# LayerNorm row scaling split between the Scalar and Vector engines, FFN gate spreading moved after the loop, and the first column product after a norm reordered

A Trainium2 kernel in raw Bass, reviewed for correctness before it was run.

## The reference

~~~python
import math
import jax, jax.numpy as jnp
from jax import lax
import numpy as np
D_MODEL = 1024
BATCH = 1
SEQ = 256
DEPTH = 2
N_MIXERS = 2
N_DIFF_LAYERS = (DEPTH + 1) // 2
N_NSA_LAYERS = DEPTH // 2
DEEPNORM_ALPHA = (2 * DEPTH) ** 0.25
DEEPNORM_BETA = (8 * DEPTH) ** -0.25
LN_EPS = 1e-5
RMS_EPS = 1e-5
NEG_INF = -1e30
FORCED_SCORE = 1e6
DIFF_HEADS = 8
DIFF_HEAD_DIM = 64
DIFF_V_DIM = 2 * DIFF_HEAD_DIM
DIFF_Q_BLOCK = 128
NSA_HEADS = 16
NSA_GROUPS = 4
NSA_HEAD_DIM = 64
NSA_CMP_LEN = 32
NSA_CMP_STRIDE = 16
NSA_CMP_HIDDEN = 128
NSA_SLC_LEN = 64
NSA_SLC_TOPK = 16
NSA_WINDOW = 512
NSA_Q_BLOCK = 64
FFN_HIDDEN = -(-8 * D_MODEL // (3 * 256)) * 256
kernel_name = 'hybrid_diffattn_nsa_deepnorm_adaln'
def layer_norm(x, g, b):
    xf = x.astype(jnp.float32)
    mu = jnp.mean(xf, axis=-1, keepdims=True)
    var = jnp.mean(jnp.square(xf - mu), axis=-1, keepdims=True)
    return ((xf - mu) * lax.rsqrt(var + LN_EPS) * g.astype(jnp.float32) + b.astype(jnp.float32)).astype(x.dtype)
def rms_norm(x, g):
    xf = x.astype(jnp.float32)
    y = xf * lax.rsqrt(jnp.mean(jnp.square(xf), axis=-1, keepdims=True) + RMS_EPS)
    return (y * g.astype(jnp.float32)).astype(x.dtype)
def alibi_slopes(n_heads):
    return 2.0 ** (-8.0 * jnp.arange(1, n_heads + 1, dtype=jnp.float32) / n_heads)
def masked_softmax(s, mask):
    p = jax.nn.softmax(jnp.where(mask, s, NEG_INF), axis=-1)
    return jnp.where(mask, p, 0.0)
def diff_attention(h, w_in, w_out, lam_q1, lam_k1, lam_q2, lam_k2, subln_g, layer_idx):
    B, T, _ = h.shape
    H, dh = DIFF_HEADS, DIFF_HEAD_DIM
    q, k, v = jnp.split(h @ w_in, 3, axis=-1)
    q = q.reshape(B, T, H, 2, dh)
    k = k.reshape(B, T, H, 2, dh)
    v = v.reshape(B, T, H, DIFF_V_DIM)
    lam_init = 0.8 - 0.6 * math.exp(-0.3 * layer_idx)
    f32 = jnp.float32
    lam = (jnp.exp(jnp.sum(lam_q1.astype(f32) * lam_k1.astype(f32)))
           - jnp.exp(jnp.sum(lam_q2.astype(f32) * lam_k2.astype(f32))) + lam_init)
    slopes = alibi_slopes(H)[:, None, None, None]
    scale = dh ** -0.5
    outs = []
    for qb in range(T // DIFF_Q_BLOCK):
        start = qb * DIFF_Q_BLOCK
        end = start + DIFF_Q_BLOCK
        qi = q[:, start:end]
        kj = k[:, :end]
        vj = v[:, :end]
        dist = (jnp.arange(start, end)[:, None] - jnp.arange(end)[None, :]).astype(f32)
        s = jnp.einsum('bqhcd,bkhcd->bhcqk', qi, kj).astype(f32) * scale - slopes * dist
        p = masked_softmax(s, dist >= 0)
        a = p[:, :, 0] - lam * p[:, :, 1]
        outs.append(jnp.einsum('bhqk,bkhe->bqhe', a.astype(vj.dtype), vj))
    o = jnp.concatenate(outs, axis=1)
    o = rms_norm(o, subln_g) * (1.0 - lam_init)
    return o.reshape(B, T, H * DIFF_V_DIM) @ w_out
def compress_blocks(x, win_idx, pos, w1, w2):
    B, _, G, d = x.shape
    n_cmp, L = win_idx.shape
    blk = x[:, win_idx] + pos[:, None, :]
    blk = blk.transpose(0, 1, 3, 2, 4).reshape(B, n_cmp, G, L * d)
    return jax.nn.gelu(blk @ w1) @ w2
def cmp_to_slc_weights(n_cmp, n_slc):
    c_start = jnp.arange(n_cmp) * NSA_CMP_STRIDE
    s_start = jnp.arange(n_slc) * NSA_SLC_LEN
    ov = (jnp.minimum(c_start[:, None] + NSA_CMP_LEN, s_start[None, :] + NSA_SLC_LEN)
          - jnp.maximum(c_start[:, None], s_start[None, :]))
    return jnp.clip(ov, 0).astype(jnp.float32) / NSA_CMP_LEN
def nsa_attention(h, w_in, cmp_pos_k, cmp_pos_v, cmp_k_w1, cmp_k_w2, cmp_v_w1, cmp_v_w2, w_out):
    B, T, _ = h.shape
    H, G, d = NSA_HEADS, NSA_GROUPS, NSA_HEAD_DIM
    hpg = H // G
    QB, W, LS = NSA_Q_BLOCK, NSA_WINDOW, NSA_SLC_LEN
    f32 = jnp.float32
    sizes = [H * d] + [G * d] * 6 + [H * 3]
    parts = jnp.split(h @ w_in, np.cumsum(sizes)[:-1].tolist(), axis=-1)
    q = parts[0].reshape(B, T, G, hpg, d)
    k_c, v_c, k_s, v_s, k_w, v_w = [p.reshape(B, T, G, d) for p in parts[1:7]]
    gates = jax.nn.sigmoid(parts[7].astype(f32)).astype(h.dtype).reshape(B, T, G, hpg, 3)
    n_cmp = (T - NSA_CMP_LEN) // NSA_CMP_STRIDE + 1
    n_slc = T // LS
    k_sel = min(NSA_SLC_TOPK, n_slc)
    win_idx = jnp.arange(n_cmp)[:, None] * NSA_CMP_STRIDE + jnp.arange(NSA_CMP_LEN)[None, :]
    kc = compress_blocks(k_c, win_idx, cmp_pos_k, cmp_k_w1, cmp_k_w2)
    vc = compress_blocks(v_c, win_idx, cmp_pos_v, cmp_v_w1, cmp_v_w2)
    kpos_c = win_idx[:, -1]
    overlap = cmp_to_slc_weights(n_cmp, n_slc)
    ksb = k_s.reshape(B, n_slc, LS, G, d).transpose(0, 3, 1, 2, 4)
    vsb = v_s.reshape(B, n_slc, LS, G, d).transpose(0, 3, 1, 2, 4)
    kw_pad = jnp.pad(k_w, ((0, 0), (W, 0), (0, 0), (0, 0)))
    vw_pad = jnp.pad(v_w, ((0, 0), (W, 0), (0, 0), (0, 0)))
    slopes = alibi_slopes(H).reshape(G, hpg)
    scale = d ** -0.5
    b_ix = jnp.arange(B)[:, None, None, None]
    g_ix = jnp.arange(G)[None, :, None, None]
    blk_ids = jnp.arange(n_slc)
    def one_block(qb):
        start = qb * QB
        qi = lax.dynamic_slice_in_dim(q, start, QB, axis=1)
        gi = lax.dynamic_slice_in_dim(gates, start, QB, axis=1)
        qpos = start + jnp.arange(QB)
        dist_c = (qpos[:, None] - kpos_c[None, :]).astype(f32)
        s_c = (jnp.einsum('bqghd,bngd->bghqn', qi, kc).astype(f32) * scale
               - slopes[:, :, None, None] * dist_c)
        p_c = masked_softmax(s_c, dist_c >= 0)
        o_c = jnp.einsum('bghqn,bngd->bqghd', p_c.astype(vc.dtype), vc)
        imp = jnp.einsum('bghqn,nj->bgqj', p_c, overlap)
        q_blk = qpos // LS
        forced = ((blk_ids[None, :] == 0) | (blk_ids[None, :] == q_blk[:, None])
                  | (blk_ids[None, :] == q_blk[:, None] - 1))
        causal_blk = blk_ids[None, :] * LS <= qpos[:, None]
        imp = jnp.where(causal_blk, jnp.where(forced, FORCED_SCORE, imp), NEG_INF)
        _, top_idx = lax.top_k(imp, k_sel)
        ksel = ksb[b_ix, g_ix, top_idx]
        vsel = vsb[b_ix, g_ix, top_idx].reshape(B, G, QB, k_sel * LS, d)
        kpos_s = top_idx[..., None] * LS + jnp.arange(LS)
        dist_s = (qpos[None, None, :, None, None] - kpos_s).astype(f32).reshape(B, G, 1, QB, k_sel * LS)
        s_s = (jnp.einsum('bqghd,bgqkld->bghqkl', qi, ksel).astype(f32).reshape(B, G, hpg, QB, k_sel * LS)
               * scale - slopes[None, :, :, None, None] * dist_s)
        p_s = masked_softmax(s_s, dist_s >= 0)
        o_s = jnp.einsum('bghqm,bgqmd->bqghd', p_s.astype(vsel.dtype), vsel)
        kw = lax.dynamic_slice_in_dim(kw_pad, start, W + QB, axis=1)
        vw = lax.dynamic_slice_in_dim(vw_pad, start, W + QB, axis=1)
        kpos_w = start - W + jnp.arange(W + QB)
        dist_w = qpos[:, None] - kpos_w[None, :]
        mask_w = (dist_w >= 0) & (dist_w < W) & (kpos_w[None, :] >= 0)
        s_w = (jnp.einsum('bqghd,bkgd->bghqk', qi, kw).astype(f32) * scale
               - slopes[:, :, None, None] * dist_w.astype(f32))
        p_w = masked_softmax(s_w, mask_w)
        o_w = jnp.einsum('bghqk,bkgd->bqghd', p_w.astype(vw.dtype), vw)
        o = gi[..., 0:1] * o_c + gi[..., 1:2] * o_s + gi[..., 2:3] * o_w
        return o.reshape(B, QB, H * d)
    o = lax.map(one_block, jnp.arange(T // QB))
    o = o.transpose(1, 0, 2, 3).reshape(B, T, H * d)
    return o @ w_out
def swiglu(h, w_gu, w_down):
    g, u = jnp.split(h @ w_gu, 2, axis=-1)
    return (jax.nn.silu(g) * u) @ w_down
def setup_inputs(seed: int = 0) -> dict:
    key = jax.random.key(seed)
    ks = iter(jax.random.split(key, 32))
    f32 = jnp.float32
    def nrm(shape, scale):
        return jax.random.normal(next(ks), shape, f32) * scale
    D, beta = D_MODEL, DEEPNORM_BETA
    Hd, dh = DIFF_HEADS, DIFF_HEAD_DIM
    Hn, G, d = NSA_HEADS, NSA_GROUPS, NSA_HEAD_DIM
    Lc = NSA_CMP_LEN
    x = nrm((BATCH, SEQ, D), 1.0)
    c = nrm((BATCH, D), 1.0)
    diff_w_in = jnp.concatenate([nrm((N_DIFF_LAYERS, D, 2 * Hd * dh), D ** -0.5),
                                 nrm((N_DIFF_LAYERS, D, 2 * Hd * dh), D ** -0.5),
                                 nrm((N_DIFF_LAYERS, D, Hd * DIFF_V_DIM), beta * D ** -0.5)], axis=-1)
    diff_w_out = nrm((N_DIFF_LAYERS, Hd * DIFF_V_DIM, D), beta * (Hd * DIFF_V_DIM) ** -0.5)
    diff_lam_q1 = nrm((N_DIFF_LAYERS, dh), 0.1)
    diff_lam_k1 = nrm((N_DIFF_LAYERS, dh), 0.1)
    diff_lam_q2 = nrm((N_DIFF_LAYERS, dh), 0.1)
    diff_lam_k2 = nrm((N_DIFF_LAYERS, dh), 0.1)
    diff_subln_g = 1.0 + nrm((N_DIFF_LAYERS, DIFF_V_DIM), 0.02)
    col_scale = jnp.concatenate([jnp.ones((Hn * d,), f32)]
                                + [jnp.full((G * d,), s, f32) for s in (1.0, beta, 1.0, beta, 1.0, beta)]
                                + [jnp.ones((Hn * 3,), f32)])
    nsa_w_in = nrm((N_NSA_LAYERS, D, col_scale.shape[0]), D ** -0.5) * col_scale
    nsa_cmp_pos_k = nrm((N_NSA_LAYERS, Lc, d), 0.1)
    nsa_cmp_pos_v = nrm((N_NSA_LAYERS, Lc, d), 0.1)
    nsa_cmp_k_w1 = nrm((N_NSA_LAYERS, Lc * d, NSA_CMP_HIDDEN), (Lc * d) ** -0.5)
    nsa_cmp_k_w2 = nrm((N_NSA_LAYERS, NSA_CMP_HIDDEN, d), NSA_CMP_HIDDEN ** -0.5)
    nsa_cmp_v_w1 = nrm((N_NSA_LAYERS, Lc * d, NSA_CMP_HIDDEN), (Lc * d) ** -0.5)
    nsa_cmp_v_w2 = nrm((N_NSA_LAYERS, NSA_CMP_HIDDEN, d), NSA_CMP_HIDDEN ** -0.5)
    nsa_w_out = nrm((N_NSA_LAYERS, Hn * d, D), beta * (Hn * d) ** -0.5)
    ada_w = nrm((DEPTH, D, 6 * D), 0.1 * D ** -0.5)
    ada_b = nrm((DEPTH, 6 * D), 0.01)
    ln_mix_g = 1.0 + nrm((DEPTH, D), 0.02)
    ln_mix_b = nrm((DEPTH, D), 0.02)
    ln_ffn_g = 1.0 + nrm((DEPTH, D), 0.02)
    ln_ffn_b = nrm((DEPTH, D), 0.02)
    ffn_w_gu = nrm((DEPTH, D, 2 * FFN_HIDDEN), beta * D ** -0.5)
    ffn_w_down = nrm((DEPTH, FFN_HIDDEN, D), beta * FFN_HIDDEN ** -0.5)
    return {'x': x, 'c': c,
            'diff_w_in': diff_w_in, 'diff_w_out': diff_w_out,
            'diff_lam_q1': diff_lam_q1, 'diff_lam_k1': diff_lam_k1,
            'diff_lam_q2': diff_lam_q2, 'diff_lam_k2': diff_lam_k2, 'diff_subln_g': diff_subln_g,
            'nsa_w_in': nsa_w_in, 'nsa_cmp_pos_k': nsa_cmp_pos_k, 'nsa_cmp_pos_v': nsa_cmp_pos_v,
            'nsa_cmp_k_w1': nsa_cmp_k_w1, 'nsa_cmp_k_w2': nsa_cmp_k_w2,
            'nsa_cmp_v_w1': nsa_cmp_v_w1, 'nsa_cmp_v_w2': nsa_cmp_v_w2, 'nsa_w_out': nsa_w_out,
            'ada_w': ada_w, 'ada_b': ada_b,
            'ln_mix_g': ln_mix_g, 'ln_mix_b': ln_mix_b, 'ln_ffn_g': ln_ffn_g, 'ln_ffn_b': ln_ffn_b,
            'ffn_w_gu': ffn_w_gu, 'ffn_w_down': ffn_w_down}
def reference(x, c, diff_w_in, diff_w_out, diff_lam_q1, diff_lam_k1, diff_lam_q2, diff_lam_k2,
              diff_subln_g, nsa_w_in, nsa_cmp_pos_k, nsa_cmp_pos_v, nsa_cmp_k_w1, nsa_cmp_k_w2,
              nsa_cmp_v_w1, nsa_cmp_v_w2, nsa_w_out, ada_w, ada_b, ln_mix_g, ln_mix_b,
              ln_ffn_g, ln_ffn_b, ffn_w_gu, ffn_w_down):
    for i in range(DEPTH):
        mod = jax.nn.silu(c) @ ada_w[i] + ada_b[i]
        sh_a, sc_a, g_a, sh_f, sc_f, g_f = jnp.split(mod[:, None, :], 6, axis=-1)
        h = x * (1.0 + sc_a) + sh_a
        j = i // N_MIXERS
        if i % N_MIXERS == 0:
            y = diff_attention(h, diff_w_in[j], diff_w_out[j], diff_lam_q1[j], diff_lam_k1[j],
                               diff_lam_q2[j], diff_lam_k2[j], diff_subln_g[j], i)
        else:
            y = nsa_attention(h, nsa_w_in[j], nsa_cmp_pos_k[j], nsa_cmp_pos_v[j], nsa_cmp_k_w1[j],
                              nsa_cmp_k_w2[j], nsa_cmp_v_w1[j], nsa_cmp_v_w2[j], nsa_w_out[j])
        x = layer_norm(DEEPNORM_ALPHA * x + (1.0 + g_a) * y, ln_mix_g[i], ln_mix_b[i])
        h = x * (1.0 + sc_f) + sh_f
        x = layer_norm(DEEPNORM_ALPHA * x + (1.0 + g_f) * swiglu(h, ffn_w_gu[i], ffn_w_down[i]),
                       ln_ffn_g[i], ln_ffn_b[i])
    return x
_drawn_inputs = setup_inputs
def setup_inputs(seed=0):
    import zlib
    import numpy as np
    out = dict(_drawn_inputs(seed))
    spreads = {}
    factors = {'diff_lam_q1': 200.0,
     'diff_lam_k1': 2.861,
     'diff_lam_k2': 107.744,
     'diff_subln_g': 21.66,
     'nsa_cmp_pos_k': 8.0,
     'nsa_cmp_pos_v': 6.264,
     'nsa_cmp_k_w1': 6.555,
     'nsa_cmp_k_w2': 6.728,
     'ada_b': 4.253}
    for name, (base, spread) in spreads.items():
        noise = np.random.default_rng([zlib.crc32(name.encode()), seed]).standard_normal(out[name].shape)
        drawn = base * np.exp(spread * noise) if base else spread * noise
        out[name] = __import__('jax').numpy.asarray(drawn.astype(out[name].dtype))
    for name, factor in factors.items():
        out[name] = (out[name] * factor).astype(out[name].dtype)
    return out
~~~

## The kernel before

This version passed the check below.

Parts that the change does not touch are left out, as marked.

~~~python
from contextlib import ExitStack
import concourse.bass as bass
from concourse import mybir
F32 = mybir.dt.float32
F32R = mybir.dt.float32r
ALU = mybir.AluOpType
ACT = mybir.ActivationFunctionType
AX = mybir.AxisListType
P = 128
D = 1024
T = 256
KT = D // P
QT = T // P
HID = 2816
HT = HID // P
HEADS = 8
TILES = 8
N_CMP = 15
BANK = 512
ALPHA = 4.0 ** 0.25
LN_EPS = 1e-5
RMS_EPS = 1e-5
SCALE = 0.125
LAM_INIT = 0.8 - 0.6
FAR_BELOW = -3.0e38
C_HEAD = 0
C_FFN = (8, 40)
C_NSA = 30
C_Q = 36
N_COL = 62
R_V, R_OUT, R_DOWN = 0, (8, 38), (16, 46)
N_ROW = 68
SIDE_W1 = 72
COL_RING, ROW_RING, SIDE_RING = 3, 3, 4
COL_SPLIT, ROW_SPLIT = 2, 3
FFN_SLOTS = 6
LOOP_TILES = 6
GROUP_BESIDE_NORM = {0: 6, 1: 8, 2: 11}
LAST = 3
def side(e):
    return 8 * e if 8 * e < SIDE_W1 else 8 * e + 4
def decoder(nc, col_w, row_w, side_w, ada_bias, cols, xT, x_nat, ln_rows, lam, subln, gate_w, pos, w2, consts, out):
    ctx = ExitStack()
    with ctx:
        def sb(name, shape, dt=F32):
            return ctx.enter_context(nc.sbuf_tensor(name, shape, dt))
        def sem(name):
            return ctx.enter_context(nc.semaphore(name))
# ... lines 49 to 69 left out
        c_rep = sb("c_rep", [P, KT, 32])
        zeros = sb("zeros", [P, P], F32R)
        modcol = sb("modcol", [P, 12, KT])
        fold = sb("fold", [P, 4, 2, KT])
        gate_sb = sb("gate_sb", [P, QT * 48])
        gate_wsb = sb("gate_wsb", [P, KT, 48])
        pos_sb = sb("pos_sb", [P, 2, 16])
        w2_sb = sb("w2_sb", [P, 192])
        gel = sb("gel", [P, 2, 4, 16])
        kcb = sb("kcb", [P, 2, 2, 16])
        sc = sb("sc", [P, 512])
        sml = sb("sml", [P, 8, 40])
        stats = sb("stats", [P, QT, 24])
        silu_sb8 = sb("silu_c_cols", [P, KT])
        lam_t = sb("lam_t", [P, 5])
        lam_sums, lam_exps, neg_lam = lam_t[:, 0:2], lam_t[:, 2:4], lam_t[:, 4:5]
        half = sb("half", [P, 1])
        og = sb("og", [P, 8, 64])
        ident = consts_sb[:, 0:128]
        dist = consts_sb[:, 128:512]
        dist_c = consts_sb[:, 512:1024]
        own_half = consts_sb[:, 1024:1026]
        gate_row = scratch[:, 0:1024]
        silu_sb = scratch[:, 1024:1536].rearrange("p (s n) -> p s n", s=2)
        hid_sb = scratch[:, 1536:2048].rearrange("p (s n) -> p s n", s=2)
# ... lines 95 to 112 left out
        psum = ctx.enter_context(nc.psum_tensor("psum", [P, 8 * BANK], F32))
# ... lines 114 to 124 left out
        row_hi_made, row_lo_made, row_used = sem("row_hi_made"), sem("row_lo_made"), sem("row_used")
        side_used, modrow_made, modT_done, modcol_made = (sem(n) for n in ("side_used", "modrow_made", "modT_done", "modcol_made"))
        gate_spread, gate_made = sem("gate_spread"), sem("gate_made")
        fold_made = sem("fold_made")
        aff_dve, aff_act, h_hi_made, h_made = (sem(n) for n in ("aff_dve", "aff_act", "h_hi_made", "h_made"))
        v_act, v_dve = sem("v_act"), sem("v_dve")
        lam_ready, lam_sum, lam_exp = sem("lam_ready"), sem("lam_sum"), sem("lam_exp")
        qk_made, scored, biased, bias_ready, max_made, exp_made, mixed = (
            sem(n) for n in ("qk_made", "scored", "biased", "bias_ready", "max_made", "exp_made", "mixed"))
        at_done, at_act, pv_done, squared, ms_made, rstd_made, o_made, ot_done, o_hi_made, o_lo_made = (
            sem(n) for n in ("at_done", "at_act", "pv_done", "squared", "ms_made", "rstd_made", "o_made",
                             "ot_done", "o_hi_made", "o_lo_made"))
        y_done, y_read, z_made, var_made, ln_rstd, xn_made, xt_done, x_updated, x_scaled = (
            sem(n) for n in ("y_done", "y_read", "z_made", "var_made", "ln_rstd", "xn_made", "xt_done", "x_updated", "x_scaled"))
        silu_made, hid_made, act_hi_made, act_lo_made = (sem(n) for n in ("silu_made", "hid_made", "act_hi_made", "act_lo_made"))
        gates_done, gates_exp, gates_made = sem("gates_done"), sem("gates_exp"), sem("gates_made")
        kv_evac, swapped, blk_made = sem("kv_evac"), sem("swapped"), sem("blk_made")
        last_rows = sem("last_rows")
        cmp_zeroed, gelu_made, gel_spread, w2_done, cmp_evac = (
            sem(n) for n in ("cmp_zeroed", "gelu_made", "gel_spread", "w2_done", "cmp_evac"))
        c_scored, c_biased, c_exp, c_made, c_tr, c_evac, c_out, c_added = (
            sem(n) for n in ("c_scored", "c_biased", "c_exp", "c_made", "c_tr", "c_evac", "c_out", "c_added"))
        vcp_made = sem("vcp_made")
        first_scored = sem("first_scored")
        dve_done = sem("dve_done")
        pool_done = sem("pool_done")
# ... lines 151 to 162 left out
        def _(sp):
# ... lines 164 to 175 left out
            def load_side(*chunks):
                for c in chunks:
                    for e in range(12):
                        if c == side(e):
                            if e >= 2:
                                sp.wait_ge(modrow_made, e - 1)
                            sp.dma_start(bias_rows[:, e % 2, :], ada_bias[e, :, :]).then_inc(bias_loaded[e % 2], 16)
                    if c >= SIDE_RING:
# ... lines 184 to 211 left out
            for layer in range(2):
# ... lines 213 to 238 left out
                load_row(r0 + 20)
                sp.wait_ge(x_updated, 4 * layer + 2)
                load_ln_rows(2 * layer + 1)
                if layer == 0:
# ... lines 243 to 245 left out
                if layer == 0:
# ... lines 247 to 262 left out
                    load_side(*range(side(9) + 4, side(10) + 8))
            sp.wait_ge(x_updated, 7)
            sp.dma_start(out[0, :, :], x_sb[:, 0, :]).then_inc(out_stored, 16)
            sp.wait_ge(last_rows, 1)
            sp.dma_start(out[1, :, :], x_sb[:, 1, :]).then_inc(out_stored, 16)
            sp.wait_ge(out_stored, 32)
        @block.tensor
        def _(pe):
            def three(dst, sh, sl, mh, ml, start, stop, **kw):
                nc.tensor.matmul(dst, sh, mh, start=start, stop=False, **kw)
                nc.tensor.matmul(dst, sh, ml, start=False, stop=False, **kw)
                return nc.tensor.matmul(dst, sl, mh, start=False, stop=stop, **kw)
            def col_views(c):
                return (col_hi[:, c % COL_SPLIT, :].rearrange("p (k n) -> p k n", k=KT),
                        col_lo[:, c % COL_SPLIT, :].rearrange("p (k n) -> p k n", k=KT))
            def col_product(c, dst, b=None, stage=None):
                pe.wait_ge(col_lo_made, at(c + 1, b))
                wh, wl = col_views(c)
                for i in range(2):
                    for k in range(KT):
                        if stage is not None and i == 0:
                            pe.wait_ge(h_made, 8 * stage + k + 1)
                        last = three(dst[:, 256 * i:256 * i + 256], wh[:, k, 128 * i:128 * i + 128],
                                     wl[:, k, 128 * i:128 * i + 128], h_hi[:, k, :], h_lo[:, k, :],
                                     k == 0, k == KT - 1)
                last.then_inc(col_used, 1)
            def col_product_natural(c, dst):
                pe.wait_ge(col_lo_made, c + 1)
                wh, wl = col_views(c)
                for q in range(QT):
                    for k in range(KT):
                        last = three(dst[:, 256 * q:256 * q + 256], h_hi[:, k, 128 * q:128 * q + 128],
                                     h_lo[:, k, 128 * q:128 * q + 128], wh[:, k, :], wl[:, k, :], k == 0, k == KT - 1)
                last.then_inc(col_used, 1)
            def row_tile(c, q, j, sh, sl, y0, start, stop, **kw):
                cols = slice(BANK * j, BANK * j + BANK)
                return three(bank(y0 + 2 * q + j), sh[:, 128 * q:128 * q + 128], sl[:, 128 * q:128 * q + 128],
# ... lines 300 to 306 left out
            def last_row_products(chunks, slots, y0, ready, first_ready, **kw):
                for q in range(QT):
                    for j in range(2):
# ... lines 310 to 315 left out
                        if q == 0 or j == 0:
                            last.then_inc(y_done, 1)
                        else:
                            last.then_inc(row_used, len(chunks))
# ... lines 320 to 327 left out
            def mod_transpose(slot, dst):
# ... lines 329 to 331 left out
                last.then_inc(modT_done, 1)
            def gate_part(slot, dst, r):
                for i in range(2):
                    j = 2 * r + i
# ... lines 336 to 343 left out
            pe.wait_ge(consts_in, 16)
            pe.wait_ge(modrow_made, 1)
            mod_transpose(0, bank(2))
            pe.wait_ge(modrow_made, 2)
            mod_transpose(1, bank(3))
            for k in range(KT):
                pe.wait_ge(h_made, k + 1)
                if k == 0:
                    pe.wait_ge(modcol_made, 2)
# ... lines 353 to 368 left out
            def transpose_probs(h):
                if h >= 1:
                    pe.wait_ge(at_act, h)
                if h in (5, 7):
                    pe.wait_ge(modrow_made, 4 if h == 5 else 5)
                    mod_transpose(0, bank(2)[:, 384:392])
                if h == 6:
# ... lines 376 to 396 left out
            def head_ada(t, i):
# ... lines 398 to 402 left out
                elif k == 0:
                    pe.wait_ge(modrow_made, e)
                ada_chunk(e, k, bank(0)[:, 0:256])
            qk_diff = kv_sb[:, 0:1024].rearrange("p (s n) -> p s n", s=2)
# ... lines 407 to 444 left out
            gate_part(1, bank(2), 0)
            out_product(0, 2)
            pe.wait_ge(gate_made, 1)
            gate_part(1, bank(2), 1)
            out_product(0, 3)
            transpose_out(7)
            head_ada(8, 6)
            out_product(0, 4)
            head_ada(8, 7)
            last_out_products(0)
            def transpose_rows(n, y0, ybank):
                for q in range(QT):
                    pe.wait_ge(xn_made, 2 * n + q + 1)
                    if n == 0 and q == 0:
                        pe.wait_ge(modrow_made, 6)
                        pe.wait_ge(gate_made, 2)
                        pe.wait_ge(o_lo_made, HEADS)
                    for k in range(KT):
                        o = 128 * (k % 4)
                        last = nc.tensor.transpose(bank(y0 + 2 * (k // 4) + q)[:, o:o + 128], xn[:, q, 128 * k:128 * k + 128], ident)
                    last.then_inc(xt_done, 1)
                    if q == 0:
                        pe.wait_ge(z_made, 4 * n + 2)
                        group_beside_norm(n, ybank, range(4))
            def group_beside_norm(n, ybank, chunks):
                for k in chunks:
                    ada_chunk(GROUP_BESIDE_NORM[n], k, bank(ybank)[:, 0:256])
            def ffn(layer):
                c0, r0, j0 = C_FFN[layer], R_DOWN[layer], HT * layer
                def hidden(j, b=None, stage=None):
                    if j >= 2:
                        pe.wait_ge(hid_made, at(j0 + j - 1, b))
                    col_product(c0 + j, bank(6 + j % 2), b, stage)
                def down(j, b=None):
                    pe.wait_ge(act_lo_made, at(j0 + j + 1, b))
                    s = j % FFN_SLOTS
                    row_product(r0 + j, o_hi[:, s, :], o_lo[:, s, :], 0, False, False, b, skip_group_check=True)
                hidden(0, stage=2 * layer + 1)
                if layer == 0:
                    pe.wait_ge(zero_ready, 1)
                for i in range(4):
                    nc.tensor.matmul(bank(i), zeros[:, :], h_hi[:, 0:2, :].rearrange("p k n -> p (k n)"),
                                     start=True, stop=False, skip_group_check=True)
                group_beside_norm(2 * layer, 5, (4, 5))
                hidden(1)
                group_beside_norm(2 * layer, 5, (6, 7))
                pe.wait_ge(modrow_made, 7 if layer == 0 else 12)
                gate_part(2, bank(4), 0)
                with pe.Fori(0, 3) as b:
                    for i in (1, 2, 3):
                        hidden(2 * i, b)
                        hidden(2 * i + 1, b)
                        down(2 * i - 2, b)
                        down(2 * i - 1, b)
                pe.wait_ge(gate_made, 4 * layer + 3)
                gate_part(2, bank(4), 1)
                hidden(20)
                down(18)
                if layer == 0:
                    for k in range(4):
                        ada_chunk(7, k, bank(5)[:, 0:256])
                    pe.wait_ge(gate_made, 4)
                    mod_transpose(0, bank(4))
                hidden(21)
                if layer == 0:
                    for k in range(4, 8):
                        ada_chunk(7, k, bank(5)[:, 0:256])
                last_row_products([r0 + j for j in range(HT - LAST, HT)], [j % FFN_SLOTS for j in range(HT - LAST, HT)],
                                  0, act_lo_made, j0 + HT - LAST + 1, skip_group_check=True)
                if layer == 0:
                    pe.wait_ge(modrow_made, 8)
                    pe.wait_ge(modcol_made, 5)
                    mod_transpose(1, bank(4))
# ... lines 518 to 585 left out
            def nsa_transpose(t, u):
                if t == 0 and u == 0:
                    pe.wait_ge(modrow_made, 9)
                    pe.wait_ge(qk_made, HEADS + 4)
                else:
                    pe.wait_ge(at_act, HEADS + 2 * t + u)
                if t == 4 and u == 0:
                    pe.wait_ge(modrow_made, 10)
                    mod_transpose(0, bank(1)[:, 384:392])
                if t == 4 and u == 1:
# ... lines 596 to 680 left out
            pe.wait_ge(at_act, HEADS + 2 * TILES)
            pe.wait_ge(modrow_made, 11)
            gate_part(1, bank(2), 0)
            out_product(1, 0)
# ... lines 685 to 698 left out
        def _(act):
# ... lines 700 to 719 left out
            nc.scalar.activation(lam_exps, lam_sums, ACT.Exp).then_inc(lam_exp, 1)
            def input_tiles(stage):
                act.wait_ge(fold_made, stage + 1)
                if stage == 0:
                    act.wait_ge(xT_in, 16)
                else:
                    act.wait_ge(xt_done, 2 * stage)
                    y0 = 4 if stage == 2 else 0
                def affine(k):
# ... lines 729 to 731 left out
                    nc.scalar.activation(dst, src, ACT.Identity, scale=fold[:, stage, 0, k:k + 1],
                                         bias=fold[:, stage, 1, k:k + 1]).then_inc(aff_act, 1)
                for k in range(KT):
                    if k < 4:
                        act.wait_ge(aff_dve, 4 * stage + k + 1)
                    else:
                        act.wait_ge(aff_act, 4 * stage + k - 3)
                    nc.scalar.activation(h_hi[:, k, :], h_f[:, k, :], ACT.Copy).then_inc(h_hi_made, 1)
                    if k < 4:
                        affine(4 + k)
# ... lines 742 to 764 left out
            def squares(h):
                act.wait_ge(pv_done, h + 1)
                for q in range(QT):
                    nc.scalar.activation(sq_junk[:, h % 2, q, :], bank(3)[:, 128 * q:128 * q + 128], ACT.Square,
                                         scale=sml[:, h, 12 + q:13 + q], accum_out=sml[:, h, 18 + q:19 + q]).then_inc(squared, 1)
            def out_hi(h):
                act.wait_ge(ot_done, h + 1)
# ... lines 772 to 780 left out
                if t == 7:
                    copy_modcol(2, 3, bank(2)[:, 384:392])
                if t >= 1:
                    exps(t - 1)
                if t >= 3:
                    out_hi(t - 3)
                if t >= 2:
                    squares(t - 2)
                if t < HEADS:
                    split_col(C_HEAD + t + 2)
                if t >= 6:
                    split_row(R_OUT[0] + t - 6)
            def copy_gate(i, src, r):
                act.wait_ge(gate_spread, i + 1)
                nc.scalar.activation(gate_row[:, BANK * r:BANK * r + BANK], src, ACT.Copy).then_inc(gate_made, 1)
            copy_probs(7)
            copy_modcol(3, 4, bank(2)[:, 384:392])
            split_row(R_OUT[0] + 3)
            out_hi(6)
            squares(7)
            copy_gate(0, bank(2), 0)
            split_row(R_OUT[0] + 4)
            copy_gate(1, bank(2), 1)
            split_row(R_OUT[0] + 5)
            out_hi(7)
            split_row(R_OUT[0] + 6)
            split_row(R_OUT[0] + 7)
            def ffn(layer):
                c0, r0, j0 = C_FFN[layer], R_DOWN[layer], HT * layer
                def silu(j, b=None):
                    act.wait_ge(col_used, at(c0 + j + 1, b))
                    if j >= 2:
# ... lines 813 to 821 left out
                    split_col(c0 + 2 * i + 2, b)
                    hid_hi(2 * i - 1, b)
                    silu(2 * i + 1, b)
                    split_col(c0 + 2 * i + 3, b)
                    hid_hi(2 * i, b)
                    split_row(r0 + 2 * i, b)
                    split_row(r0 + 2 * i + 1, b)
                silu(0)
                split_col(c0 + 2)
                silu(1)
                split_col(c0 + 3)
                hid_hi(0)
                copy_gate(4 * layer + 2, bank(4), 0)
                split_row(r0)
                split_row(r0 + 1)
                with act.Fori(0, 3) as b:
                    for i in (1, 2, 3):
                        step(i, b)
                copy_gate(4 * layer + 3, bank(4), 1)
                silu(20)
                split_row(r0 + 20)
                hid_hi(19)
                if layer == 0:
                    copy_modcol(4, 6, bank(4))
                    split_col(C_NSA)
                silu(21)
                split_row(r0 + 21)
                hid_hi(20)
                hid_hi(21)
                if layer == 0:
                    copy_modcol(5, 7, bank(4))
            input_tiles(1)
            ffn(0)
            input_tiles(2)
            split_col(C_NSA + 1)
            for i in range(6):
                act.wait_ge(col_used, C_NSA + i + 1)
                if i < 2:
                    dst = kvc[:, i, :, :].rearrange("p g n -> p (g n)")
                elif i < 4:
                    dst = kk[:, i - 2, :, :].rearrange("p g n -> p (g n)")
                else:
                    dst = vv[:, i - 4, :, :].rearrange("p q n -> p (q n)")
                if i == 2:
                    act.wait_ge(x_updated, 4)
                nc.scalar.activation(dst, bank(2 * (i % 2)), ACT.Copy).then_inc(kv_evac, 1)
                split_col(C_NSA + i + 2)
                if i == 0:
                    act.wait_ge(gates_done, 1)
                    nc.scalar.activation(gate_sb[:, :], bank(5)[:, 0:96], ACT.Exp, scale=-1.0).then_inc(gates_exp, 1)
            act.wait_ge(cmp_zeroed, 1)
            act.wait_ge(side_used, SIDE_W1 + 4)
# ... lines 874 to 895 left out
            for t in range(TILES + 1):
                if t == 1:
                    act.wait_ge(c_biased, 1)
                    nc.scalar.activation(sc[:, :], sc[:, :], ACT.Exp, scale=SCALE).then_inc(c_exp, 1)
                if t >= 1:
                    for u in range(2):
# ... lines 902 to 917 left out
                    nsa_out_hi(t - 2)
            split_row(R_OUT[1] + 3)
            copy_gate(4, bank(2), 0)
            copy_modcol(7, 10, bank(1))
            split_row(R_OUT[1] + 4)
            split_col(C_FFN[1])
            copy_gate(5, bank(2), 1)
            split_row(R_OUT[1] + 5)
            nsa_out_hi(7)
            split_row(R_OUT[1] + 6)
            split_row(R_OUT[1] + 7)
            split_col(C_FFN[1] + 1)
            input_tiles(3)
            ffn(1)
        @block.vector
        def _(dve):
            own = [0]
            def then(ins):
                own[0] += 1
                ins.then_inc(dve_done, 1)
                dve.wait_ge(dve_done, own[0])
            def split_col(c, b=None):
                dve.wait_ge(col_hi_made, at(c + 1, b))
                nc.vector.tensor_tensor(col_lo[:, c % COL_SPLIT, :], col_raw[:, c % COL_RING, :],
                                        col_hi[:, c % COL_SPLIT, :].bitcast(F32), ALU.subtract).then_inc(col_lo_made, 1)
            def split_row(c, b=None):
                dve.wait_ge(row_hi_made, at(c + 1, b))
                nc.vector.tensor_tensor(row_lo[:, c % ROW_SPLIT, :], row_raw[:, c % ROW_RING, :],
                                        row_hi[:, c % ROW_SPLIT, :].bitcast(F32), ALU.subtract).then_inc(row_lo_made, 1)
            def make_modrow(e, src, slot):
                one = 0.0 if e % 6 in (0, 3) else 1.0
# ... lines 949 to 954 left out
                nc.vector.scalar_tensor_tensor(modrow[:, slot, :], src, one, bias_rows[:, e % 2, :], ALU.add, ALU.add)\
                    .then_inc(modrow_made, 1)
            def make_modcol(n, e, src):
                dve.wait_ge(modT_done, n + 1)
                nc.vector.tensor_copy(modcol[:, e, :].rearrange("p (j i) -> p i j", j=4),
                                      src[:, 0:8].rearrange("p (i j) -> p i j", i=2)).then_inc(modcol_made, 1)
            def make_fold(stage, shift, scale, ncol):
                a, b = fold[:, stage, 0, :], fold[:, stage, 1, :]
                dve.wait_ge(modcol_made, ncol)
# ... lines 964 to 970 left out
                nc.vector.tensor_tensor(b, b, modcol[:, shift, :], ALU.add).then_inc(fold_made, 1)
            def input_tiles(stage):
                if stage == 0:
                    dve.wait_ge(xT_in, 16)
                    dve.wait_ge(fold_made, 1)
                else:
                    dve.wait_ge(xt_done, 2 * stage)
                    dve.wait_ge(fold_made, stage + 1)
                    y0 = 4 if stage == 2 else 0
                def affine(k):
# ... lines 981 to 983 left out
                    nc.vector.tensor_scalar(dst, src, fold[:, stage, 0, k:k + 1], fold[:, stage, 1, k:k + 1],
                                            ALU.mult, ALU.add).then_inc(aff_dve, 1)
                affine(0)
                for k in range(KT):
                    if k < 3:
                        affine(k + 1)
                    dve.wait_ge(h_hi_made, 8 * stage + k + 1)
                    nc.vector.tensor_tensor(h_lo[:, k, :], h_f[:, k, :], h_hi[:, k, :].bitcast(F32), ALU.subtract)\
                        .then_inc(h_made, 1)
            def norm(n, y0):
                row_end = (R_OUT[0] + 8, R_DOWN[0] + 22, R_OUT[1] + 8, R_DOWN[1] + 22)[n]
                dve.wait_ge(gate_made, 2 * n + 2)
                dve.wait_ge(x_in, 16)
                if n >= 1:
                    dve.wait_ge(x_updated, 2 * n)
                if n in (0, 2):
                    dve.wait_ge(ot_done, HEADS * (n // 2 + 1))
                def half_rows(q, j):
                    i = 2 * q + j
                    if i < 3:
                        dve.wait_ge(y_done, 3 * n + i + 1)
                    else:
                        dve.wait_ge(row_used, row_end)
                    cols = slice(BANK * j, BANK * j + BANK)
                    z = xn[:, q, cols]
                    nc.vector.tensor_tensor(z, bank(y0 + i), gate_row[:, cols], ALU.mult).then_inc(y_read, 1)
                    dve.wait_ge(y_read, 4 * n + i + 1)
                    nc.vector.scalar_tensor_tensor(z, x_sb[:, q, cols], ALPHA, z, ALU.mult, ALU.add).then_inc(z_made, 1)
                    dve.wait_ge(z_made, 4 * n + i + 1)
                    return nc.vector.bn_stats(stats[:, q, 6 * j:6 * j + 6], z)
                def variance(q):
                    st = stats[:, q, :]
                    then(nc.vector.bn_aggr(st[:, 12:14], st[:, 0:12]))
                    nc.vector.tensor_scalar(st[:, 14:15], st[:, 13:14], LN_EPS, None, ALU.add).then_inc(var_made, 1)
                def normalise_rows(q):
                    z, st = xn[:, q, :], stats[:, q, :]
                    dve.wait_ge(ln_rstd, 2 * n + q + 1)
                    nc.vector.tensor_scalar(z, z, st[:, 12:13], st[:, 15:16], ALU.subtract, ALU.mult).then_inc(xn_made, 1)
                half_rows(0, 0)
                then(half_rows(0, 1))
                variance(0)
                half_rows(1, 0)
                if n == 1:
                    make_fold(2, 6, 7, 6)
                normalise_rows(0)
                then(half_rows(1, 1))
                variance(1)
                if n < 3:
                    normalise_rows(1)
            dve.wait_ge(silu_c, 1)
            nc.vector.tensor_copy(c_rep[:, :, :], silu_sb8[:, :].unsqueeze(2).broadcast_to([P, KT, 32])).then_inc(c_ready, 1)
            nc.vector.memset(kcb[:, :, :, :], 0.0)
            nc.vector.memset(gel[:, :, :, :], 0.0).then_inc(cmp_zeroed, 1)
            dve.wait_ge(small_in, 80)
            then(nc.vector.tensor_tensor(og[:, 0:2, :], lam_sb[:, 0:4:2, :], lam_sb[:, 1:4:2, :], ALU.mult))
            nc.vector.tensor_reduce(lam_sums, og[:, 0:2, :], op=ALU.add, axis=AX.X).then_inc(lam_sum, 1)
            dve.wait_ge(lam_exp, 1)
            then(nc.vector.tensor_tensor(neg_lam, lam_exps[:, 1:2], lam_exps[:, 0:1], ALU.subtract))
            then(nc.vector.tensor_scalar(neg_lam, neg_lam, -LAM_INIT, None, ALU.add))
            then(nc.vector.tensor_scalar(subln_sb, subln_sb, 1.0 - LAM_INIT, None, ALU.mult))
            split_row(0)
# ... lines 1045 to 1057 left out
            def bias_max(h):
# ... lines 1059 to 1068 left out
                dve.wait_ge(biased, 4 * h + 4)
                nc.vector.tensor_scalar(sml[:, h, 4:8], sml[:, h, 0:4], -SCALE, None, ALU.mult).then_inc(max_made, 1)
            def mix(h):
                s = sml[:, h, :]
# ... lines 1073 to 1079 left out
                last.then_inc(mixed, 1)
            def normalise(h):
                s = sml[:, h, :]
                dve.wait_ge(squared, 2 * h + 2)
                nc.vector.tensor_scalar(s[:, 20:22], s[:, 18:20], 1.0 / P, RMS_EPS, ALU.mult, ALU.add).then_inc(ms_made, 1)
                dve.wait_ge(rstd_made, h + 1)
                then(nc.vector.tensor_tensor(s[:, 24:26], s[:, 22:24], s[:, 12:14], ALU.mult))
# ... lines 1087 to 1190 left out
            for c in range(6):
# ... lines 1192 to 1197 left out
                if c == 3:
                    dve.wait_ge(swapped, 32)
                    dve.wait_ge(x_updated, 4)
                if c in (3, 4):
                    make_blocks(c - 3)
# ... lines 1203 to 1211 left out
            nc.vector.tensor_tensor(vcb.rearrange("p g (u d) -> p g u d", u=2),
                                    bank(3)[:, 192:448].rearrange("p (g u d) -> p g u d", g=2, u=2),
                                    own_half.unsqueeze(1).unsqueeze(3).broadcast_to([P, 2, 2, 64]), ALU.mult).then_inc(cmp_evac, 1)
            split_col(C_Q + 3)
            split_row(R_OUT[1])
# ... lines 1217 to 1236 left out
            def combine(t):
# ... lines 1238 to 1246 left out
                nc.vector.tensor_tensor(og[:, :, :], bank(3).rearrange("p (i d) -> p i d", i=8),
                                        s[:, 32:40].unsqueeze(2).broadcast_to([P, 8, 64]), ALU.mult).then_inc(o_made, 1)
                dve.wait_ge(o_made, HEADS + t + 1)
                o4 = og[:, :, :].rearrange("p (u q s) d -> p u q s d", u=2, q=2)
# ... lines 1251 to 1260 left out
            for t in range(TILES + 1):
# ... lines 1262 to 1267 left out
                if t == 0:
                    dve.wait_ge(c_scored, 1)
                    then(nc.vector.tensor_tensor(sc[:, :], bank(0), dist_c, ALU.add))
                    then(nc.vector.tensor_reduce(smc[:, 0, :], s3, op=ALU.max, axis=AX.X))
                    nc.vector.tensor_tensor(s3, s3, smc[:, 0, :].unsqueeze(2).broadcast_to([P, 32, 16]), ALU.subtract).then_inc(c_biased, 1)
                    dve.wait_ge(c_exp, 1)
                    then(nc.vector.tensor_reduce(smc[:, 1, :], s3, op=ALU.add, axis=AX.X))
# ... lines 1275 to 1278 left out
                    then(nc.vector.scalar_tensor_tensor(sc[:, :], dist_c, -1.0e29, sc[:, :], ALU.is_gt, ALU.mult))
                    nc.vector.tensor_tensor(s3, s3, smc[:, 3, :].unsqueeze(2).broadcast_to([P, 32, 16]), ALU.mult).then_inc(c_made, 1)
                if t == TILES:
                    make_modrow(10, bank(4)[:, 0:256], 0)
# ... lines 1283 to 1301 left out
            then(nc.vector.scalar_tensor_tensor(z, z, st[:, 12:13], kv_sb[:, 0:D], ALU.subtract, ALU.mult))
            dve.wait_ge(ln_rstd, 8)
            nc.vector.scalar_tensor_tensor(x_sb[:, 1, :], z, st[:, 15:16], kv_sb[:, D:2 * D], ALU.mult, ALU.add).then_inc(last_rows, 1)
        @block.gpsimd
        def _(pool):
            own = [0]
            def then(ins):
                own[0] += 1
                ins.then_inc(pool_done, 1)
                pool.wait_ge(pool_done, own[0])
            pool.dma_start(lam_sb.rearrange("p a n -> p (a n)"), lam[0, :].partition_broadcast(P)).then_inc(small_in, 16)
            pool.dma_start(subln_sb, subln[0, :].partition_broadcast(P)).then_inc(small_in, 16)
            pool.dma_start(gate_wsb[:, :, :], gate_w).then_inc(small_in, 16)
            pool.dma_start(pos_sb[:, :, :], pos).then_inc(small_in, 16)
            pool.dma_start(w2_sb[:, :], w2).then_inc(small_in, 16)
            nc.gpsimd.memset(zeros[:, :].bitcast(F32), 0.0).then_inc(zero_ready, 1)
            then(nc.gpsimd.memset(half[:, :], -0.5))
            pool.wait_ge(consts_in, 16)
            def bias(slot, slope, n):
                nc.gpsimd.tensor_scalar(bias_t[:, slot, :], dist, slope / SCALE, 1.0, ALU.mult, ALU.mult).then_inc(bias_ready, 1)
            def rstd(dst, src):
                return nc.gpsimd.tensor_tensor(dst, src, half[:, :].broadcast_to([P, dst.shape[1]]), ALU.pow)
            def row_rstd(h):
                pool.wait_ge(ms_made, h + 1)
                rstd(sml[:, h, 22:24], sml[:, h, 20:22]).then_inc(rstd_made, 1)
            for h in range(HEADS):
                if h >= 2:
                    pool.wait_ge(biased, 4 * (h - 1))
                bias(h % 2, 2.0 ** -(h + 1), h)
                if h >= 3:
                    row_rstd(h - 3)
            for h in range(HEADS - 3, HEADS):
                row_rstd(h)
            def norm(n):
                for q in range(QT):
                    pool.wait_ge(var_made, 2 * n + q + 1)
                    rstd(stats[:, q, 15:16], stats[:, q, 14:15]).then_inc(ln_rstd, 1)
                pool.wait_ge(lnrow_in, 16 * (n + 1))
                for q in range(QT if n < 3 else 1):
                    pool.wait_ge(xn_made, 2 * n + q + 1)
                    nc.gpsimd.tensor_tensor(x_sb[:, q, :], xn[:, q, :], kv_sb[:, 0:D], ALU.mult).then_inc(x_scaled, 1)
                    pool.wait_ge(x_scaled, 2 * n + q + 1)
                    nc.gpsimd.tensor_tensor(x_sb[:, q, :], x_sb[:, q, :], kv_sb[:, D:2 * D], ALU.add).then_inc(x_updated, 1)
            norm(0)
            norm(1)
            pool.wait_ge(kv_evac, 2)
            pool.dma_start(kvs[64:128, :, :, :].rearrange("p v g n -> p (v g n)"), kvc[0:64, :, :, :].rearrange("p v g n -> p (v g n)")).then_inc(swapped, 16)
            pool.dma_start(kvs[0:64, :, :, :].rearrange("p v g n -> p (v g n)"), kvc[64:128, :, :, :].rearrange("p v g n -> p (v g n)")).then_inc(swapped, 16)
            for t in range(TILES):
                for u in range(2):
                    if t >= 1:
                        pool.wait_ge(biased, 4 * HEADS + 8 * (t - 1) + 4 * u + 4)
                    else:
                        pool.wait_ge(biased, 4 * HEADS)
                    head = 4 * (2 * (t // 4) + u) + t % 4
                    bias(u, 2.0 ** (-0.5 * (head + 1)), t)
            norm(2)
            norm(3)
def kernel(x, c, diff_w_in, diff_w_out, diff_lam_q1, diff_lam_k1, diff_lam_q2, diff_lam_k2, diff_subln_g,
# ... lines 1361 to 1419 left out
    args = [nc.dram_tensor(n, a.shape, mybir.dt.from_np(a.dtype), kind="ExternalInput").ap() for n, a in arrays.items()]
    args.append(nc.dram_tensor("out_x", (QT, P, D), F32, kind="ExternalOutput").ap())
# ... lines 1422 to 1425 left out
~~~

## The change

The change shortens the path from each LayerNorm to the next matmuls. The Scalar engine now scales all of row block 0 and the upper half of row block 1 as `z*rstd - mean*rstd`, while the Vector engine scales only the lower half of row block 1, each with its own semaphore. The first column product of a stage walks k in the outer loop, so each pair of matmuls can start as soon as that slice of `h` is split. In each layer the first FFN gate spread and copy move behind the main loop, and one `make_fold` moves off the critical path.

~~~diff
--- before.py
+++ after.py
@@ -78,9 +78,9 @@
         gel = sb("gel", [P, 2, 4, 16])
         kcb = sb("kcb", [P, 2, 2, 16])
         sc = sb("sc", [P, 512])
         sml = sb("sml", [P, 8, 40])
-        stats = sb("stats", [P, QT, 24])
+        stats = sb("stats", [P, QT, 20])
         silu_sb8 = sb("silu_c_cols", [P, KT])
         lam_t = sb("lam_t", [P, 5])
         lam_sums, lam_exps, neg_lam = lam_t[:, 0:2], lam_t[:, 2:4], lam_t[:, 4:5]
         half = sb("half", [P, 1])
@@ -133,10 +133,10 @@
             sem(n) for n in ("qk_made", "scored", "biased", "bias_ready", "max_made", "exp_made", "mixed"))
         at_done, at_act, pv_done, squared, ms_made, rstd_made, o_made, ot_done, o_hi_made, o_lo_made = (
             sem(n) for n in ("at_done", "at_act", "pv_done", "squared", "ms_made", "rstd_made", "o_made",
                              "ot_done", "o_hi_made", "o_lo_made"))
-        y_done, y_read, z_made, var_made, ln_rstd, xn_made, xt_done, x_updated, x_scaled = (
-            sem(n) for n in ("y_done", "y_read", "z_made", "var_made", "ln_rstd", "xn_made", "xt_done", "x_updated", "x_scaled"))
+        y_done, y_read, z_made, var_made, ln_rstd, shift_made, rows0_made, rows1_made, rows1_end_made, xt_done, x_updated, x_scaled = (
+            sem(n) for n in ("y_done", "y_read", "z_made", "var_made", "ln_rstd", "shift_made", "rows0_made", "rows1_made", "rows1_end_made", "xt_done", "x_updated", "x_scaled"))
         silu_made, hid_made, act_hi_made, act_lo_made = (sem(n) for n in ("silu_made", "hid_made", "act_hi_made", "act_lo_made"))
         gates_done, gates_exp, gates_made = sem("gates_done"), sem("gates_exp"), sem("gates_made")
         kv_evac, swapped, blk_made = sem("kv_evac"), sem("swapped"), sem("blk_made")
         last_rows = sem("last_rows")
@@ -277,15 +277,17 @@
                         col_lo[:, c % COL_SPLIT, :].rearrange("p (k n) -> p k n", k=KT))
             def col_product(c, dst, b=None, stage=None):
                 pe.wait_ge(col_lo_made, at(c + 1, b))
                 wh, wl = col_views(c)
-                for i in range(2):
-                    for k in range(KT):
-                        if stage is not None and i == 0:
-                            pe.wait_ge(h_made, 8 * stage + k + 1)
-                        last = three(dst[:, 256 * i:256 * i + 256], wh[:, k, 128 * i:128 * i + 128],
-                                     wl[:, k, 128 * i:128 * i + 128], h_hi[:, k, :], h_lo[:, k, :],
-                                     k == 0, k == KT - 1)
+                order = [(i, k) for i in range(2) for k in range(KT)]
+                if stage is not None:
+                    order = [(i, k) for k in range(KT) for i in range(2)]
+                for i, k in order:
+                    if stage is not None and i == 0:
+                        pe.wait_ge(h_made, 8 * stage + k + 1)
+                    last = three(dst[:, 256 * i:256 * i + 256], wh[:, k, 128 * i:128 * i + 128],
+                                 wl[:, k, 128 * i:128 * i + 128], h_hi[:, k, :], h_lo[:, k, :],
+                                 k == 0, k == KT - 1, skip_group_check=stage is not None)
                 last.then_inc(col_used, 1)
             def col_product_natural(c, dst):
                 pe.wait_ge(col_lo_made, c + 1)
                 wh, wl = col_views(c)
@@ -453,14 +455,16 @@
             head_ada(8, 7)
             last_out_products(0)
             def transpose_rows(n, y0, ybank):
                 for q in range(QT):
-                    pe.wait_ge(xn_made, 2 * n + q + 1)
+                    pe.wait_ge((rows0_made, rows1_made)[q], n + 1)
                     if n == 0 and q == 0:
                         pe.wait_ge(modrow_made, 6)
                         pe.wait_ge(gate_made, 2)
                         pe.wait_ge(o_lo_made, HEADS)
                     for k in range(KT):
+                        if q == 1 and k == 4:
+                            pe.wait_ge(rows1_end_made, n + 1)
                         o = 128 * (k % 4)
                         last = nc.tensor.transpose(bank(y0 + 2 * (k // 4) + q)[:, o:o + 128], xn[:, q, 128 * k:128 * k + 128], ident)
                     last.then_inc(xt_done, 1)
                     if q == 0:
@@ -487,19 +491,19 @@
                                      start=True, stop=False, skip_group_check=True)
                 group_beside_norm(2 * layer, 5, (4, 5))
                 hidden(1)
                 group_beside_norm(2 * layer, 5, (6, 7))
-                pe.wait_ge(modrow_made, 7 if layer == 0 else 12)
-                gate_part(2, bank(4), 0)
                 with pe.Fori(0, 3) as b:
                     for i in (1, 2, 3):
                         hidden(2 * i, b)
                         hidden(2 * i + 1, b)
                         down(2 * i - 2, b)
                         down(2 * i - 1, b)
+                pe.wait_ge(modrow_made, 7 if layer == 0 else 12)
+                gate_part(2, bank(4), 0)
+                hidden(20)
                 pe.wait_ge(gate_made, 4 * layer + 3)
                 gate_part(2, bank(4), 1)
-                hidden(20)
                 down(18)
                 if layer == 0:
                     for k in range(4):
                         ada_chunk(7, k, bank(5)[:, 0:256])
@@ -789,8 +793,15 @@
                 if t < HEADS:
                     split_col(C_HEAD + t + 2)
                 if t >= 6:
                     split_row(R_OUT[0] + t - 6)
+            def normalise(n):
+                for q, lo, done in ((0, 0, rows0_made), (1, BANK, rows1_end_made)):
+                    if n == 3 and q == 1:
+                        break
+                    act.wait_ge(shift_made, 2 * n + q + 1)
+                    z, st = xn[:, q, lo:D], stats[:, q, :]
+                    nc.scalar.activation(z, z, ACT.Identity, scale=st[:, 15:16], bias=st[:, 16:17]).then_inc(done, 1)
             def copy_gate(i, src, r):
                 act.wait_ge(gate_spread, i + 1)
                 nc.scalar.activation(gate_row[:, BANK * r:BANK * r + BANK], src, ACT.Copy).then_inc(gate_made, 1)
             copy_probs(7)
@@ -830,16 +841,16 @@
                 split_col(c0 + 2)
                 silu(1)
                 split_col(c0 + 3)
                 hid_hi(0)
-                copy_gate(4 * layer + 2, bank(4), 0)
                 split_row(r0)
                 split_row(r0 + 1)
                 with act.Fori(0, 3) as b:
                     for i in (1, 2, 3):
                         step(i, b)
+                copy_gate(4 * layer + 2, bank(4), 0)
+                silu(20)
                 copy_gate(4 * layer + 3, bank(4), 1)
-                silu(20)
                 split_row(r0 + 20)
                 hid_hi(19)
                 if layer == 0:
                     copy_modcol(4, 6, bank(4))
@@ -849,10 +860,12 @@
                 hid_hi(20)
                 hid_hi(21)
                 if layer == 0:
                     copy_modcol(5, 7, bank(4))
+            normalise(0)
             input_tiles(1)
             ffn(0)
+            normalise(1)
             input_tiles(2)
             split_col(C_NSA + 1)
             for i in range(6):
                 act.wait_ge(col_used, C_NSA + i + 1)
@@ -926,10 +939,12 @@
             nsa_out_hi(7)
             split_row(R_OUT[1] + 6)
             split_row(R_OUT[1] + 7)
             split_col(C_FFN[1] + 1)
+            normalise(2)
             input_tiles(3)
             ffn(1)
+            normalise(3)
         @block.vector
         def _(dve):
             own = [0]
             def then(ins):
@@ -1014,23 +1029,25 @@
                 def variance(q):
                     st = stats[:, q, :]
                     then(nc.vector.bn_aggr(st[:, 12:14], st[:, 0:12]))
                     nc.vector.tensor_scalar(st[:, 14:15], st[:, 13:14], LN_EPS, None, ALU.add).then_inc(var_made, 1)
-                def normalise_rows(q):
-                    z, st = xn[:, q, :], stats[:, q, :]
+                def shift_of(q):
+                    st = stats[:, q, :]
                     dve.wait_ge(ln_rstd, 2 * n + q + 1)
-                    nc.vector.tensor_scalar(z, z, st[:, 12:13], st[:, 15:16], ALU.subtract, ALU.mult).then_inc(xn_made, 1)
+                    nc.vector.tensor_scalar(st[:, 16:17], st[:, 12:13], st[:, 15:16], -1.0, ALU.mult, ALU.mult).then_inc(shift_made, 1)
                 half_rows(0, 0)
                 then(half_rows(0, 1))
                 variance(0)
                 half_rows(1, 0)
-                if n == 1:
-                    make_fold(2, 6, 7, 6)
-                normalise_rows(0)
+                shift_of(0)
                 then(half_rows(1, 1))
                 variance(1)
                 if n < 3:
-                    normalise_rows(1)
+                    shift_of(1)
+                    z, st = xn[:, 1, 0:BANK], stats[:, 1, :]
+                    nc.vector.tensor_scalar(z, z, st[:, 12:13], st[:, 15:16], ALU.subtract, ALU.mult).then_inc(rows1_made, 1)
+                if n == 1:
+                    make_fold(2, 6, 7, 6)
             dve.wait_ge(silu_c, 1)
             nc.vector.tensor_copy(c_rep[:, :, :], silu_sb8[:, :].unsqueeze(2).broadcast_to([P, KT, 32])).then_inc(c_ready, 1)
             nc.vector.memset(kcb[:, :, :, :], 0.0)
             nc.vector.memset(gel[:, :, :, :], 0.0).then_inc(cmp_zeroed, 1)
@@ -1337,9 +1354,11 @@
                     pool.wait_ge(var_made, 2 * n + q + 1)
                     rstd(stats[:, q, 15:16], stats[:, q, 14:15]).then_inc(ln_rstd, 1)
                 pool.wait_ge(lnrow_in, 16 * (n + 1))
                 for q in range(QT if n < 3 else 1):
-                    pool.wait_ge(xn_made, 2 * n + q + 1)
+                    pool.wait_ge((rows0_made, rows1_made)[q], n + 1)
+                    if q == 1:
+                        pool.wait_ge(rows1_end_made, n + 1)
                     nc.gpsimd.tensor_tensor(x_sb[:, q, :], xn[:, q, :], kv_sb[:, 0:D], ALU.mult).then_inc(x_scaled, 1)
                     pool.wait_ge(x_scaled, 2 * n + q + 1)
                     nc.gpsimd.tensor_tensor(x_sb[:, q, :], x_sb[:, q, :], kv_sb[:, D:2 * D], ALU.add).then_inc(x_updated, 1)
             norm(0)
~~~

## The check

The check is the build for the chip, then a run in the instruction-level simulator with its race detector on. The run must end, and the outputs must be finite and agree with the reference within bounds. The ways it can end:

A. it passes
B. a data race: two accesses to the same memory (SBUF, PSUM or DRAM) that nothing orders, a PSUM bank conflict among them
C. a semaphore race: a wait that different increments can meet, or an increment or clear that is not ordered with a wait and can change what the wait sees
D. deadlock or hang: instructions wait on each other for ever, whether the build finds the cycle, the simulator stops, or the run times out
E. NaN or inf turns up in an output or on the way
F. wrong values: finite, but they differ from the reference by more than the check allows
G. a read of memory that was never written or still holds another tile's data, or an access out of bounds
H. the build refuses the kernel: no space, an operand or instruction that the hardware rules do not allow, or a check of the builder such as low-precision accumulation
I. the chip stops the program with an error

## The review, before the run

**Norm semaphores.** `shift_of` increments `shift_made` twice for n = 0..2 and once for n = 3. This matches `act.wait_ge(shift_made, 2 * n + q + 1)`, with the `n == 3 and q == 1` break. `rows0_made` reaches 4, and the other two row semaphores reach 3. PE and Pool wait for `n + 1` only where that increment exists. Safe.

**`xn`.** ACT rewrites `xn[:, 0, :]` only after `shift_made`, a later DVE instruction than both `bn_stats` reads of that row. In row block 1, DVE takes columns 0:512 and ACT takes 512:1024, so they are disjoint. PE waits for `rows1_end_made` at `k == 4`, and Pool waits for both halves. Safe.

**`stats`.** The highest visible column is 16, so 20 columns suffice. Column 16 is rewritten one norm later, after `dve.wait_ge(x_updated, 2 * n)`. Pool reached that count only after ACT's row semaphores. Safe.

**`make_fold(2, 6, 7, 6)`.** It used to order `copy_modcol(5, 7, bank(4))` before the norm-1 transposes into bank 4. ACT program order now does that: the copy precedes `normalise(1)`, and PE waits for `rows0_made`. Both `input_tiles(2)` still wait for `fold_made`. Safe.

**Gate move.**
- After the loop PE runs gate part 0, `hidden(20)`, the wait for `gate_made` at `4 * layer + 3`, then gate part 1.
- ACT runs `copy_gate(4 * layer + 2)`, `silu(20)`, `copy_gate(4 * layer + 3)`, which is the same order.
- `hidden(20)` needs only work that ACT and DVE finish in the loop, so no cycle forms.
- Bank 4 is read before it is overwritten.
- The `modrow_made` wait still precedes `ada_chunk(7, ...)` in bank 5. Safe.

**Reordered `col_product`.** This deserves the least trust. In the FFN, `hidden(0, stage=2 * layer + 1)` passes `bank(6)`. Both outputs, `dst[:, 0:256]` and `dst[:, 256:512]`, are fp32 halves of one 2 KiB bank on the same 128 partitions. The old order finished group i = 0 before group i = 1 started. The new order is `[(i, k) for k in range(KT) for i in range(2)]`, while the start flag stays `k == 0` for both groups.

The instruction trace is:
1. (0,0): start clears the bank's written bits. The k = 0 products go to columns 0:256 and set their bits.
2. (1,0): start clears the bits of the whole bank again, columns 0:256 included. The data stays.
3. (0,1): this has no start and finds clear bits in 0:256, so its first matmul overwrites the k = 0 sum.
4. (0,2) to (0,7) accumulate on that.

The Trainium skill's PSUM page states this rule: a start clears bits over the full bank and the written quadrants, and a second open group makes the first one overwrite its partial sum with no error raised. Group i = 1 is correct, because nothing clears the bits after its own start. The safe form would start only at `k == 0 and i == 0`. `skip_group_check=stage is not None` silences the group check that would object to two open groups.

**Size of the error.** One of eight k slices, 128 of 1024 contraction terms, is lost for 128 hidden units of tile 0 in each layer's FFN. Those pre-activations are off by about sqrt(1/8), or 35%. Those units are 128 of 2816, so the FFN output is off by several percent and the normalised `x` by a few parts in a thousand. The hi/lo three-product scheme targets near-fp32 agreement, so this should exceed the bound. Any other product called with `stage` suffers the same loss. All values remain finite, and one engine issues these matmuls in order, so no race is reported.

**Numerics elsewhere.** `z*rstd + (-mean*rstd)` is equivalent at fp32.

Chances: A 0.11, B 0.05, C 0.01, D 0.03, E 0.01, F 0.75, G 0.01, H 0.03, I 0.00.

Forecast: F

## The result

The version gave wrong values.

~~~text
output 0 (1, 256, 1024): relative error 2.347e-02 (under 2e-2 is asked for); farthest at (0, 88, 321): -0.16003963351249695 for -0.34987565875053406
~~~

## The repair

A later version passed the same check. Against the failing version:

~~~diff
--- before.py
+++ after.py
@@ -280,19 +280,19 @@
                 wh, wl = col_views(c)
                 order = [(i, k) for i in range(2) for k in range(KT)]
                 if stage is not None:
                     order = [(i, k) for k in range(KT) for i in range(2)]
                 for i, k in order:
                     if stage is not None and i == 0:
                         pe.wait_ge(h_made, 8 * stage + k + 1)
                     last = three(dst[:, 256 * i:256 * i + 256], wh[:, k, 128 * i:128 * i + 128],
                                  wl[:, k, 128 * i:128 * i + 128], h_hi[:, k, :], h_lo[:, k, :],
-                                 k == 0, k == KT - 1, skip_group_check=stage is not None)
+                                 k == 0 and (stage is None or i == 0), k == KT - 1, skip_group_check=stage is not None)
                 last.then_inc(col_used, 1)
             def col_product_natural(c, dst):
                 pe.wait_ge(col_lo_made, c + 1)
                 wh, wl = col_views(c)
                 for q in range(QT):
                     for k in range(KT):
                         last = three(dst[:, 256 * q:256 * q + 256], h_hi[:, k, 128 * q:128 * q + 128],
                                      h_lo[:, k, 128 * q:128 * q + 128], wh[:, k, :], wl[:, k, :], k == 0, k == KT - 1)
                 last.then_inc(col_used, 1)
~~~

## Why

**The fault.** `col_product` was given a second loop order, `order = [(i, k) for k in range(KT) for i in range(2)]`, for calls that pass a `stage`. The start flag stayed `k == 0` for both values of `i`. A visible call is `hidden(0, stage=2 * layer + 1)`, which writes `bank(6)`. There `dst[:, 0:256]` and `dst[:, 256:512]` are the two halves of one bank of 512 fp32 columns, on the same 128 partitions.

The Trainium skill's PSUM page says that a start clears the written bits, not the data, over the whole 2 KiB bank in every quadrant the output covers. A matmul without start adds where the bit is set and overwrites where it is clear.

**The order of events in one staged product.**
1. (i=0, k=0): the first of the three matmuls starts and clears the bank's bits. The three products land in columns 0:256 and set the bits there.
2. (i=1, k=0): the first matmul starts too. It clears the bits of columns 0:256 again while their data stays, and its products fill 256:512.
3. (i=0, k=1): there is no start and the bits are clear, so the first matmul overwrites the k=0 sum. Its two followers add to it.
4. From here both halves accumulate correctly. Half 1 is complete, because no start follows its own.

Half 0 therefore sums k = 1 to 7: 896 of 1024 contraction terms, with all three hi/lo products of k=0 lost. In the old order, i=0 had run all its k before the start of i=1. Clearing its bits then did no harm, because nothing more was added there.

Each such FFN call spoils the products of 128 weight columns of the FFN's first chunk. The values stay finite and one engine issues these matmuls in order. What results is `relative error 2.347e-02`, not a race or a NaN.

**The repair.** One line changes: `k == 0 and (stage is None or i == 0)`. Now, in a staged call, only (0,0) starts, and its start clears both halves. (1,0) finds clear bits in 256:512, so its first matmul overwrites whatever the bank held, as a start would have done. No later start clears half 0. This cures the fault.

`skip_group_check=stage is not None` is present before and after the repair, so it neither removes nor causes the wrong sums. What the group check would have said without it is not run.

The rest of the change is identical in the version that passed: the split row scaling, `shift_of`, the three row semaphores, the moved `gate_part` and `copy_gate` calls, the later `make_fold` and the smaller `stats`. None of it caused the failure.

**Not settled.** Which calls contribute how much is not shown. The two visible FFN calls alone, by the rough estimate in the review, move the normalised `x` by a few parts in a thousand, well under 2.347e-02. Growth through later layers, or staged calls in lines left out, may supply the rest. No run separates them. Why the largest difference lies at `(0, 88, 321)` is not settled either.

## On a chip

The harm would be the same on a trn2 chip: the k=0 partial sum would be overwritten silently. The Trainium skill's PSUM page reports this as measured for two open groups in one bank and quadrant, with no error raised, so in a run it shows in a comparison with a reference and not as an error. This kernel was not run on a chip.

## The review in hindsight

The review named the line, the mechanism and the letter. What decided it was tracing (0,0), (1,0), (0,1) through the written bits after noticing that both halves of `bank(6)` share one bank, while the flag stayed `k == 0`. The start condition it proposed is the repair's condition for staged calls.

The weak step is the size argument: "so this should exceed the bound". It rests on the hi/lo scheme aiming at near-fp32 agreement, but the bound was not known, and it turned out to be 2e-2. The review's own estimate, "a few parts in a thousand", would have passed under that bound. The measured 2.347e-02 clears it only narrowly. The letter was right, but the step from the estimate to the bound had no support, and the measured error is larger than the estimate, which covered the FFN calls alone.

The remark that the skip flag silences a check which would object was stated without support from any run. The trace did not depend on it. The areas it marked safe are unchanged in the version that passed.

## What to carry to other kernels

When a loop over accumulation groups is interchanged so that groups in one PSUM bank are open together, recheck every start flag. Of these groups' matmuls, none but the first issued in that bank and quadrant may start. Check that its output touches every quadrant the later groups write and that those groups use columns of their own, so that they find clear bits and overwrite. When each group runs to its end before the next begins, a start per group does not drop a partial sum; when groups are open together in one bank and quadrant, each later start makes an open group drop what it has summed. A newly added flag that skips a group check is a reason to trace the written bits by hand, because in a run a lost partial sum raises no error and shows as a difference from the reference.
